# A change to a kernel

A Trainium2 kernel in Tile. Each change is traced through the code before it is run; then its result is given, and at the end why.

## The inputs

From the reference program:

~~~python
D_MODEL = 1024
BATCH = 1
SEQ = 128
DEPTH = 1
DEC_BATCH = 1
DEC_SEQ = 512
PAST_LEN = 128
GRID_W = 64
NA_HEADS = 8
HEAD_DIM = 64
NA_WIDTH = NA_HEADS * HEAD_DIM
WIN_R = 8
WIN_C = 16
ROPE_BASE = 10000.0
DN_HEADS = 8
DN_DK = 64
DN_DV = 64
DN_QK_WIDTH = DN_HEADS * DN_DK
DN_V_WIDTH = DN_HEADS * DN_DV
DN_CONV_CH = 2 * DN_QK_WIDTH + DN_V_WIDTH
CONV_W = 5
CHUNK = 64
D_FF = 4 * D_MODEL
N_MOD = 6
EPS = 1e-6
NEG_INF = -1e30
IN_SIZES = (NA_WIDTH, NA_WIDTH, NA_WIDTH, DN_CONV_CH, 2 * DN_HEADS, 2 * DN_HEADS, DN_V_WIDTH, D_MODEL, D_MODEL)
IN_COLS = 3 * NA_WIDTH + DN_CONV_CH + 4 * DN_HEADS + DN_V_WIDTH + 2 * D_MODEL
kernel_name = 'neighbourhood_deltanet_flow_step'
_drawn_inputs = setup_inputs
def setup_inputs(seed: int = 0) -> dict:
    key = jax.random.key(seed)
    ks = jax.random.split(key, 24)
    f32 = jnp.float32
    def nrm(k, shape, s):
        return jax.random.normal(k, shape, f32) * s
    dt = jnp.exp(jax.random.uniform(ks[16], (DEPTH, 2, DN_HEADS), f32, math.log(1e-3), math.log(1e-1)))
    return {
        'x_prompt': nrm(ks[0], (BATCH, SEQ, D_MODEL), 1.0),
        'x_sample': nrm(ks[1], (DEC_BATCH, DEC_SEQ, D_MODEL), 1.0),
        'c': nrm(ks[2], (DEC_BATCH, D_MODEL), 1.0),
        'cache_na_k': nrm(ks[3], (DEC_BATCH, DEPTH, NA_HEADS, PAST_LEN, HEAD_DIM), 1.0),
        'cache_na_v': nrm(ks[4], (DEC_BATCH, DEPTH, NA_HEADS, PAST_LEN, HEAD_DIM), 1.0),
        'state_delta': nrm(ks[5], (DEC_BATCH, DEPTH, 2, DN_HEADS, DN_DK, DN_DV), DN_DK ** -0.5),
        'c_ctx': nrm(ks[6], (D_MODEL,), 1.0),
        'w_ada': nrm(ks[7], (DEPTH, D_MODEL, N_MOD * D_MODEL), 0.5 * D_MODEL ** -0.5),
        'b_ada': nrm(ks[8], (DEPTH, N_MOD * D_MODEL), 0.02),
        'norm_pre1': 1.0 + nrm(ks[9], (DEPTH, D_MODEL), 0.05),
        'norm_post1': 1.0 + nrm(ks[10], (DEPTH, D_MODEL), 0.05),
        'norm_pre2': 1.0 + nrm(ks[11], (DEPTH, D_MODEL), 0.05),
        'norm_post2': 1.0 + nrm(ks[12], (DEPTH, D_MODEL), 0.05),
        'w_in': nrm(ks[13], (DEPTH, D_MODEL, IN_COLS), D_MODEL ** -0.5),
        'conv_w': nrm(ks[14], (DEPTH, CONV_W, DN_CONV_CH), CONV_W ** -0.5),
        'a_log': jnp.log(jax.random.uniform(ks[15], (DEPTH, 2, DN_HEADS), f32, 1.0, 16.0)),
        'dt_bias': dt + jnp.log(-jnp.expm1(-dt)),
        'dn_norm': 1.0 + nrm(ks[17], (DEPTH, DN_DV), 0.05),
        'na_rpb': nrm(ks[18], (DEPTH, NA_HEADS, 2 * WIN_R - 1, 2 * WIN_C - 1), 0.02),
        'w_ao': nrm(ks[19], (DEPTH, NA_WIDTH, D_MODEL), NA_WIDTH ** -0.5),
        'w_do': nrm(ks[20], (DEPTH, DN_V_WIDTH, D_MODEL), DN_V_WIDTH ** -0.5),
        'w_out': nrm(ks[21], (DEPTH, D_MODEL, D_MODEL), D_MODEL ** -0.5),
        'w_ff1': nrm(ks[22], (DEPTH, D_MODEL, D_FF), D_MODEL ** -0.5),
        'w_ff2': nrm(ks[23], (DEPTH, D_FF, D_MODEL), D_FF ** -0.5),
    }
def setup_inputs(seed=0):
    import zlib
    import numpy as np
    out = dict(_drawn_inputs(seed))
    spreads = {}
    factors = {'norm_post1': 3.523,
     'norm_pre2': 3.638,
     'norm_post2': 4.072,
     'dn_norm': 3.936,
     'na_rpb': 200.0,
     'cache_na_k': 2.699}
    for name, (base, spread) in spreads.items():
        noise = np.random.default_rng([zlib.crc32(name.encode()), seed]).standard_normal(out[name].shape)
        drawn = base * np.exp(spread * noise) if base else spread * noise
        out[name] = __import__('jax').numpy.asarray(drawn.astype(out[name].dtype))
    for name, factor in factors.items():
        out[name] = (out[name] * factor).astype(out[name].dtype)
    return out
~~~

## The kernel

This version passes the check below. Parts that the changes do not touch are left out, as marked.

~~~python
from contextlib import ExitStack
import numpy as np
import concourse.bass as bass
import concourse.tile as tile
from concourse import mybir
from concourse._compat import with_exitstack
F32 = mybir.dt.float32
F32R = mybir.dt.float32r
BF16 = mybir.dt.bfloat16
I32 = mybir.dt.int32
AF = mybir.ActivationFunctionType
ALU = mybir.AluOpType
AX = mybir.AxisListType
PSUM = bass.MemoryType.PSUM
P = 128
D = 1024
KT = 8
T = 640
HP = 4
EPS = 1e-6
NEG = -1e30
TILES = [(0, 128), (128, 128), (256, 128), (384, 128), (512, 128)]
HALVES = [(0, 320), (320, 320)]
FILL = ("qv", "vqmqmqmqmqmqmqmgmgagagagagagagaggagggggg")
PAIRS = [(0, 0), (1, 4), (2, 3), (3, 2), (4, 1)]
_CW = {}
# ... lines 27 to 29 left out
    same = (p[:, None] // 64) == (p[None, :] // 64)
# ... lines 31 to 65 left out
_CONST = _const_arrays()
def _rope_tables():
# ... lines 68 to 72 left out
    for half, pp in ((0, pos // 64), (1, pos % 64)):
# ... lines 74 to 79 left out
    return np.concatenate([np.tile(cos, (2, 1)), np.tile(sin, (2, 1))], 1).astype(np.float32)
@with_exitstack
def body(ctx: ExitStack, tc: tile.TileContext, I, O, dbg=None):
    nc = tc.nc
    dbg = dbg or {}
    V, S, G, PE = nc.vector, nc.scalar, nc.gpsimd, nc.tensor
    def dump(name, ap):
        if name in dbg:
            nc.sync.dma_start(dbg[name], ap)
    cpool = ctx.enter_context(tc.tile_pool(name="cpool", bufs=1))
    wpool = ctx.enter_context(tc.tile_pool(name="wpool", bufs=4))
    pp = ctx.enter_context(tc.tile_pool(name="pp", bufs=2, space=PSUM))
    def ps_mm():
        return pp.tile([P, 512], F32, tag="mm", name="ps_mm", bufs=2)
    def ps_tp():
        return pp.tile([P, 512], F32, tag="tp", name="ps_tp", bufs=2)
    def ps_tb():
        return pp.tile([P, 512], F32, tag="tb", name="ps_tb", bufs=1)
    tcnt = [0]
    def ps_t3():
        tcnt[0] += 1
        return ps_tp() if tcnt[0] % 3 else ps_tb()
    def ps_st(i):
        return pp.tile([P, 512], F32, tag=f"st{i}", name=f"ps_st{i}", bufs=1)
    cst = [cpool.tile([P, _CONST[0].shape[1]], F32, tag="cst", name="cst"), None]
    nc.scalar.dma_start(cst[0], I["consts0"])
    def C(n):
        i, o, w = _CW[n]
        return cst[i][:, o : o + w]
    ident = C("ident")
    idb = cpool.tile([P, 128], BF16, tag="idb", name="idb")
    V.tensor_copy(idb, ident)
    negb = cpool.tile([P, 3, 64], BF16, tag="negb", name="negb")
# ... lines 113 to 115 left out
    def newton_rsqrt(pool, x, n, tag, post=1.0):
        y = pool.tile([P, n], F32, tag=tag + "y", name=tag + "y")
        t = pool.tile([P, n], F32, tag=tag + "t", name=tag + "t")
        i = pool.tile([P, n], I32, tag=tag + "i", name=tag + "i")
        V.tensor_scalar(i, x.bitcast(I32), 1, None, op0=ALU.logical_shift_right)
        V.tensor_scalar(y.bitcast(I32), i, -1.0, float(0x5F3759DF), op0=ALU.mult, op1=ALU.add)
        for it in range(3):
            V.scalar_tensor_tensor(t, y, -0.5, y, op0=ALU.mult, op1=ALU.mult)
            V.tensor_tensor(t, t, x, op=ALU.mult)
            V.scalar_tensor_tensor(y, t, 1.5, y, op0=ALU.add, op1=ALU.mult)
        if post != 1.0:
            V.tensor_scalar(y, y, post, None, op0=ALU.mult)
        return y
# ... lines 129 to 132 left out
    def load_raw(src, pool=None, tag="raw"):
        if raw3[0] and tag == "raw":
            raw3[1] += 1
            if raw3[1] % 3 == 0:
                pool, tag = (raw3[0], 1), "raw3"
        pool = pool or (rawp if tag == "raw" else (wpool, 4))
        raw = pool[0].tile([P, 1024], F32, tag=tag, name="raw", bufs=pool[1])
        with tc.issue_after(behind[0]) if behind else ExitStack():
            lastd[0] = nc.sync.dma_start(raw, src).ins
        return raw
    def split(raw, kt, n, pool=None, eng=V):
        pool = pool or wpool
        hi = pool.tile([P, 1024], F32R, tag="whi", name="whi")
        lo = pool.tile([P, 1024], F32R, tag="wlo", name="wlo")
        S.copy(hi, raw)
        eng.tensor_tensor(lo, raw, hi.bitcast(F32), op=ALU.subtract)
        return [x.rearrange("p (k n) -> p k n", k=kt) for x in (hi, lo)]
    def load_w(src, kt, n, pool=None, eng=V):
        return split(load_raw(src), kt, n, pool, eng)
    def load_tok(src, n, pool=None):
        kt = 1024 // n
        res = []
        for i in range(src.shape[-1] // 1024):
            hi, lo = load_w(src[:, i * 1024 : i * 1024 + 1024], kt, n, pool)
            res += [(hi[:, j], lo[:, j]) for j in range(kt)]
        return res
    def mm3(out, pairs):
        n = len(pairs)
        for i, (ah, al, bh, bl) in enumerate(pairs):
            PE.matmul(out, ah, bh, start=(i == 0), stop=False)
            PE.matmul(out, ah, bl, start=False, stop=False)
            PE.matmul(out, al, bh, start=False, stop=(i == n - 1))
    csl = cpool.tile([P, KT, 32], F32, tag="csl", name="csl")
    b_ada = cpool.tile([P, 48], F32, tag="b_ada", name="b_ada")
    npre = cpool.tile([P, 16], F32, tag="npre", name="npre")
    mod1 = cpool.tile([P, 2, 8, 2], F32, tag="mod1", name="mod1")
    mod2 = cpool.tile([P, 2, 8, 2], F32, tag="mod2", name="mod2")
    g_d = tc.dram_tile([2, 2, D], F32, name="g_d")
    with tc.tile_pool(name="small0", bufs=1) as sp0:
        c2 = sp0.tile([P, 16], F32, tag="c2", name="c2")
# ... lines 173 to 175 left out
        th0 = sp0.tile([P, 16], F32, tag="th0", name="th0")
# ... lines 177 to 180 left out
    def ada_rows(c, pool):
        raws = [load_raw(I["w_ada"][c, :, i * 1024 : i * 1024 + 1024]).rearrange("p (k n) -> p k n", k=4) for i in range(2)]
        return ada_mul(raws, pool)
    def ada_mul(raws, pool):
        ps = ps_mm()
        for k in range(KT):
            g = k % 4
            PE.matmul(ps[32 * g : 32 * g + 32, :256], csl[:, k, :], raws[k // 4][:, g, :],
                      start=(k < 4), stop=(k >= 4), tile_position=(0, 32 * g))
        rows = pool.tile([P, 256], F32, tag="gth", name="adarow", bufs=3)
        S.copy(rows, ps[:, :256])
        return rows
    def ada_cols(rows, kk, dst, bcol, nsel, pool):
        pc = ps_mm()
        for i in range(2):
            PE.matmul(pc[:, 2 * i : 2 * i + 2], rows[:, i * 128 : i * 128 + 128], C("sel"), start=True, stop=True)
        V.tensor_scalar(dst[:, 0, kk], pc[:, 0:2], b_ada[:, bcol + kk : bcol + kk + 1], None, op0=ALU.add)
        t = pool.tile([P, 2], F32, tag="adat", name="adat", bufs=2)
        V.tensor_scalar(t, pc[:, 2:4], b_ada[:, bcol + 8 + kk : bcol + 9 + kk], 1.0, op0=ALU.add, op1=ALU.add)
        V.tensor_scalar(dst[:, 1, kk], t, npre[:, nsel * 8 + kk : nsel * 8 + kk + 1], None, op0=ALU.mult)
    def ada_gate(rows, which, j, pool, gb, gn):
        pc = ps_mm()
        PE.matmul(pc[:2, :256], C("sel"), rows, start=True, stop=True)
        V.tensor_tensor(gb, gb, pc[:2, :256], op=ALU.add)
        V.tensor_tensor(gb, gb, gn, op=ALU.mult)
        nc.sync.dma_start(g_d[which, :, j * 256 : j * 256 + 256], gb)
    def gate_bcast(which, pool):
        gB = pool.tile([P, 2, D], F32, tag="gB", name="gB", bufs=1)
        for r in range(2):
            nc.scalar.dma_start(gB[:, r], g_d[which, r : r + 1, :].to_broadcast([P, D]))
        return gB
    hctx = ExitStack()
    hpool = hctx.enter_context(tc.tile_pool(name="hpool", bufs=1))
    hhi = hpool.tile([P, KT, T], F32R, tag="hhi", name="hhi")
    hlo = hpool.tile([P, KT, T], F32R, tag="hlo", name="hlo")
    gctx = ExitStack()
    gp = gctx.enter_context(tc.tile_pool(name="gp", bufs=3, side="right", reuse_waits="tile"))
    rctx = ExitStack()
    tk = rctx.enter_context(tc.tile_pool(name="tk", bufs=1))
    ba = tk.tile([P, 5, 32], F32, tag="ba", name="ba")
    kqS = tk.tile([P, 2, HP, 644], F32, tag="kqS", name="kqS")
    kt = tk.tile([P, 5, 512], F32, tag="kt", name="kt")
    xa = [tk.tile([P, 2, 640], F32, tag=f"xa{i}", name=f"xa{i}") for i in range(2)]
    beta = tk.tile([P, 5, 16], F32, tag="beta", name="beta")
    E4 = tk.tile([P, 4, 5, 8], F32, tag="E4", name="E4")
    bp = tk.tile([P, 5, 16], F32, tag="bp", name="bp")
    EgS = tk.tile([P, 10, 2, 4], F32, tag="EgS", name="EgS")
    SX = tk.tile([P, 10, 5, 8], F32, tag="SX", name="SX")
    rq2 = tk.tile([P, 10, 8], F32, tag="rq2", name="rq2")
    z_d = tc.dram_tile([P, 5, 512], F32, name="z_d")
# ... lines 231 to 236 left out
    cv = cvx.enter_context(tc.tile_pool(name="cv", bufs=1, side="right", reuse_waits="tile"))
    rawp[:] = [cv, 4]
    n1 = _CW["rl"][1]
    cst[1] = cv.tile([P, n1], F32, tag="cst1", name="cst1")
    dnw = cv.tile([P, 512], F32, tag="dnw", name="dnw")
    ab = cv.tile([P, 64], F32, tag="ab", name="ab")
    cw = cv.tile([P, 60], F32, tag="cw", name="cw")
    with tc.tile_pool(name="xp", bufs=1, side="right") as xp:
# ... lines 245 to 249 left out
        with tc.manual_schedule(engines={mybir.EngineType.SP}):
# ... lines 251 to 253 left out
            ss = xp.tile([P, 5, 2], F32, tag="ss", name="ss")
            for a, b in ((0, 2), (2, 4), (4, 5)):
                for t in range(a, b):
                    for i in range(2):
                        sq = xp.tile([P, 512], F32, tag="xsq", name="xsq", bufs=2)
                        S.activation(sq, xh[i][:, t], AF.Square, accum_out=ss[:, t, i : i + 1])
                ms = xp.tile([P, 2], F32, tag="ms", name="ms", bufs=2)[:, : b - a]
# ... lines 261 to 277 left out
            AHEAD = 2
            for kk in range(KT + AHEAD):
# ... lines 280 to 289 left out
                hf = xp.tile([P, T], F32, tag="sq", name="hf", bufs=3)
                for r, sl in ((0, slice(0, 128)), (1, slice(128, 640))):
                    S.activation(hhi[:, k, sl], xT[k][:, sl], AF.Identity,
                                 scale=mod1[:, 1, k, r : r + 1], bias=mod1[:, 0, k, r : r + 1])
                    V.tensor_scalar(hf[:, sl], xT[k][:, sl], mod1[:, 1, k, r : r + 1], mod1[:, 0, k, r : r + 1],
                                    op0=ALU.mult, op1=ALU.add)
                V.tensor_tensor(hlo[:, k], hf, hhi[:, k].bitcast(F32), op=ALU.subtract)
                for t in range(5):
# ... lines 298 to 301 left out
                    PE.matmul(zps[t], al, bh, start=False, stop=(k == KT - 1))
            nc.sync.dma_start(cst[1], I["consts1"][:, :n1])
            nc.sync.dma_start(dnw, I["dn_norm_b"])
            nc.sync.dma_start(ab[:, 0:32], I["a_dt"])
            nc.sync.dma_start(cw, I["conv_c"])
    dump("hhi", hhi.bitcast(F32))
    dump("hlo", hlo.bitcast(F32))
    def tok_pairs(t, w):
        a, n = TILES[t]
        return [(hhi[:, k, a : a + n], hlo[:, k, a : a + n], *w[k]) for k in range(KT)]
    def feat_pairs(whi, wlo, half):
        a, w = HALVES[half]
        return [(whi[:, k], wlo[:, k], hhi[:, k, a : a + w], hlo[:, k, a : a + w]) for k in range(KT)]
    TS = [0] + [132 + 128 * t for t in range(4)]
    rawp[:] = [cv, 4]
    behind.append(lastd[0])
    for t in range(5):
        ps = zps[t]
        zz = cv.tile([P, 512], F32, tag="zz", name="zz", bufs=2)
        zt = cv.tile([P, 512], F32, tag="zt", name="zt", bufs=2)
        S.activation(zt, ps, AF.Tanh, scale=0.5)
        V.scalar_tensor_tensor(zz, zt, 1.0, ps, op0=ALU.add, op1=ALU.mult)
        G.tensor_tensor(zz, zz, dnw, op=ALU.mult)
        nc.scalar.dma_start(z_d[:, t], zz)
    wba = cv.tile([P, KT, 32], F32, tag="wba", name="wba")
    with tc.issue_after(lastd[0]):
        nc.sync.dma_start(wba, I["w_ba"])
    baT = cv.tile([P, T], F32, tag="baT", name="baT")
    for half in range(2):
# ... lines 331 to 345 left out
    t1 = cv.tile([P, 5, 16], F32, tag="t1", name="t1")
    t2 = cv.tile([P, 5, 16], F32, tag="t2", name="t2")
    t3 = cv.tile([P, 5, 16], F32, tag="t3", name="t3")
# ... lines 349 to 359 left out
    po = cv.tile([P, 5, 16], F32, tag="po", name="po")
# ... lines 361 to 366 left out
    gg = cv.tile([P, 5, 16], F32, tag="gg", name="gg")
# ... lines 368 to 387 left out
    for d, m in enumerate(("m_le", "m_ge")):
# ... lines 389 to 394 left out
        for i in range(3):
# ... lines 396 to 402 left out
            for par in range(2):
                nc.sync.dma_start(ai_d[5 * d : 5 * d + 5, i, par].rearrange("m h t -> h m t"), pos[:, :, 64 * par : 64 * par + 64])
            nc.sync.dma_start(aj_d[5 * d : 5 * d + 5, i].rearrange("m h t -> h m t"), neg)
    rls = tk.tile([P, 2, 640], F32R, tag="xa0", name="rls")
    rls = [rls[0:32, d] for d in range(2)]
# ... lines 408 to 410 left out
    cb = cbx.enter_context(tc.tile_pool(name="cb", bufs=1, side="right", reuse_waits="tile"))
    SF, SB = [cb.tile([P, 5, 5, 8], F32, tag=n, name=n) for n in ("SF", "SB")]
# ... lines 413 to 415 left out
    vsc = cb.tile([P, 2, 5, 8], F32, tag="vsc", name="vsc")
    cvb = [cb.tile([P, 648], F32, tag=f"cvb{i}", name=f"cvb{i}") for i in range(2)]
# ... lines 418 to 421 left out
    ss = cb.tile([P, 5, 8], F32, tag="ss", name="ss")
    vT = cb.tile([P, HP, 644], F32, tag="vT", name="vT")
    o, _ = _CW["h0"][1:]
    halves2 = cst[1][:, o + 127 : o + 129]
    for x in range(3):
        sT = (kqS[:, 1], kqS[:, 0], vT)[x]
        pss = ps_tb() if x == 0 else None
        for hp in range(HP):
# ... lines 430 to 438 left out
            y = cb.tile([P, 644], F32, tag="y", name="y", bufs=2)
# ... lines 440 to 443 left out
            ty = cb.tile([P, 644], F32, tag="ty", name="ty", bufs=1)
            S.activation(ty, y, AF.Tanh, scale=0.5)
            V.scalar_tensor_tensor(sT[:, hp], ty, 1.0, y, op0=ALU.add, op1=ALU.mult)
            if x == 0:
                s2 = cb.tile([P, 644], F32, tag="s2", name="s2", bufs=2)
# ... lines 449 to 451 left out
        for t in range(5) if x else ():
# ... lines 453 to 455 left out
            if x == 2:
                for d in range(2):
                    vs = cb.tile([P, 644], F32, tag=("s2", "y")[d], name="vs", bufs=2)[:, :512]
# ... lines 459 to 461 left out
            else:
                S.copy(kt[:, t], ps)
                s2 = cb.tile([P, 644], F32, tag="s2", name="s2", bufs=2)[:, :512]
                S.activation(s2, ps, AF.Square)
                V.tensor_reduce(ss[:, t], s2.rearrange("p (h d) -> p h d", h=8), axis=AX.X, op=ALU.add)
        if x < 2:
            s4 = cb.tile([P, 40], F32, tag="s4", name="s4")
            V.tensor_scalar(s4, ss.rearrange("p t h -> p (t h)") if x else pss[:, :40], 4 * EPS, None, op0=ALU.add)
            rs = newton_rsqrt(cb, s4, 40, "l2", post=(0.0625 if x == 0 else 1.0)).rearrange("p (t h) -> p t h", t=5)
            if x == 0:
                for y in (SF, SB):
                    G.tensor_copy(y[:, :, 4], rs)
                continue
            bb = bp.rearrange("p t (e h) -> p e t h", e=2)
            for d in range(2):
                G.tensor_tensor(bb[:, d], beta[:, :, 8 * d : 8 * d + 8], rs, op=ALU.mult)
            V.tensor_scalar(vsc[:, 1], bb[:, 1], 0.5, None, op0=ALU.mult)
            V.scalar_tensor_tensor(vsc[:, 0], s4.rearrange("p (t h) -> p t h", t=5), 0.5, rs, op0=ALU.mult, op1=ALU.mult)
            for d in range(2):
                G.tensor_tensor(bb[:, d], bb[:, d], rs, op=ALU.mult)
            G.tensor_copy(SF[:, :, 0], bb[:, 0])
            G.tensor_tensor(SF[:, :, 1], bb[:, 0], E4[:, 1], op=ALU.mult)
            G.tensor_tensor(SB[:, :, 2], bb[:, 1], E4[:, 2], op=ALU.mult)
            for par in range(2):
                sl = slice(64 * par, 64 * par + 64)
                G.tensor_copy(SX[sl, par : par + 9 : 2], SF[sl])
                G.tensor_copy(SX[sl, 1 - par], SB[sl, 0])
                G.tensor_copy(SX[sl, 3 - par : 10 - par : 2][:, ::-1], SB[sl, 1:5])
            V.scalar_tensor_tensor(rq2, SX[:, :, 4], 4.0 / 64, SX[:, :, 4], op0=ALU.mult, op1=ALU.mult)
    cbx.close()
# ... lines 492 to 497 left out
    dp = dpx.enter_context(tc.tile_pool(name="dp", bufs=1, side="right", reuse_waits="tile"))
    dn = dctx.enter_context(tc.tile_pool(name="dn", bufs=1, reuse_waits="tile"))
    rawp[:] = [gp, 2]
    kx = tk.tile([P, 2, 640], F32, tag="xa1", name="kx")
    KQb = [[dn.tile([P, 512], F32, tag=f"KQ{d}{i}", name=f"KQ{d}{i}") for d in range(2)] for i in range(2)]
    KQb.append([kx.rearrange("p a c -> p (a c)")[:, 512 * d : 512 * d + 512] for d in range(2)])
    YZb = [[dn.tile([P, 512], F32, tag=f"YZ{d}{i}", name=f"YZ{d}{i}") for i in range(2)] for d in range(2)]
# ... lines 505 to 507 left out
    def bch(ap):
        return ap.unsqueeze(2).to_broadcast([P, 8, 64])
    def h8(ap):
        return ap.rearrange("p (h d) -> p h d", h=8)
    def tmp(name):
        return dp.tile([P, 512], F32, tag="tmp", name=name, bufs=2)
    def transpose4(src, out, ps=None):
        ps = ps_tp() if ps is None else ps
        for hp in range(HP):
            PE.transpose(ps[:, hp * 128 : hp * 128 + 128], src[:, hp * 128 : hp * 128 + 128], ident)
        S.copy(out.rearrange("p a b -> p (a b)"), ps)
    def decay(rl, neg, ps, scale=1.0):
        PE.matmul(ps, rl[0:30, 0:128], rl[0:30, 128:640], start=True, stop=False)
        PE.matmul(h8(ps), idb, negb[:, neg].unsqueeze(1).to_broadcast([P, 8, 64]), start=False, stop=True)
        Dm = tmp("Dm")
        S.activation(Dm, ps, AF.Exp, scale=scale)
        return Dm
    def hq_view(ap):
        return ap.rearrange("p (a q d) -> p q a d", a=4, q=2)
    HS = [slice(0, 64), slice(64, 128)]
    def grams(m):
        res = [ps_tp().rearrange("p (i a d) -> p i a d", i=2, a=4) for hq in range(2)]
        for hp in range(HP):
            for par in range(2):
                a = TS[m] + 64 * par
                for hq, hs in enumerate(HS):
                    PE.matmul(res[hq][HS[par], :, hp], kqS[hs, 0, hp, a : a + 64], kqS[hs, :, hp, a : a + 64], start=True, stop=True)
        return res
    QD = [slice(32 * i, 32 * i + 32) for i in range(4)]
    seen = set()
    gr_d = tc.dram_tile([4, P, 1024], F32, name="gr_d")
    def prep(mf, mb, buf):
        U = dp.tile([P, 2, 512], F32, tag="U", name="U", bufs=2)
        KQD = [KQb[buf % 3][d] for d in range(2)]
# ... lines 542 to 547 left out
        gst = [dp.tile([P, 2, 2, 4, 64], F32, tag="gst", name="gst", bufs=2) for d in range(2)]
        for d, m in ((0, mf), (1, mb)):
            if m in seen:
                nc.sync.dma_start(gst[d].rearrange("p q i a d -> p (q i a d)"), gr_d[m - 1])
        yield
        def times(out, i, D, d):
            for hq in range(2):
                V.tensor_tensor(hq_view(out)[:, hq], gr[hq][:, i], hq_view(D)[:, hq], op=ALU.mult)
        for d, m in ((0, mf), (1, mb)):
# ... lines 557 to 559 left out
            DB = tmp("DB")
# ... lines 561 to 566 left out
            if gr is None or mf != mb:
                if known:
                    gr = [gst[d][:, hq] for hq in range(2)]
                else:
                    gr = grams(m)
                    if mf != mb:
                        for hq in range(2):
                            S.copy(gst[d][:, hq], gr[hq])
                        nc.sync.dma_start(gr_d[m - 1], gst[d].rearrange("p q i a d -> p (q i a d)"))
            def rest(d=d, Dm=Dm, DB=DB):
                times(U[:, d], 0, DB, d)
                times(KQD[d], 1, Dm, d)
                if d == 1:
                    elims.append(eliminate(U, pr))
            later(0, "post", rest)
            yield
        flat = lambda t: t.rearrange("p u c -> p (u c)")
        Yp, Zp = pr["Yp"], pr["Zp"]
        pg_ = ps_tb()
# ... lines 586 to 591 left out
        Gm = dp.tile([P, 16, 32], F32, tag="Gm", name="Gm")
# ... lines 593 to 600 left out
        Zp = dp.tile([P, 16, 32], F32, tag="Zq", name="Zq")
# ... lines 602 to 610 left out
        Gm = dp.tile([P, 16, 32], F32, tag="Gm", name="Gm")
# ... lines 612 to 632 left out
    def eliminate(U, pr):
        U5 = U.rearrange("p d (h b c) -> p b (d h) c", h=8, b=4)
        Ud = dp.tile([P, 16, 16], F32, tag="Ud", name="Ud")
# ... lines 636 to 639 left out
        Y = dp.tile([P, 16, 16], F32, tag="Yd", name="Yd")
        V.tensor_copy(Y, C("i16").unsqueeze(2).to_broadcast([P, 16, 16]))
        yield
        for q in range(15, 0, -1):
            w = 16 - q
            tq = dp.tile([P, 16, 16], F32, tag="tq", name="tq")
# ... lines 646 to 650 left out
        pr["Yp"] = Yp = dp.tile([P, 16, 32], F32, tag="Yp", name="Yp", bufs=2)
        pr["Zp"] = Zp = dp.tile([P, 16, 32], F32, tag="Zp", name="Zp")
# ... lines 653 to 656 left out
    def halves(si, m):
        a = si % 2
        return [(slice(64 * a, 64 * a + 64), m[0]), (slice(64 - 64 * a, 128 - 64 * a), m[1])]
    def rhs(si, m):
        r = dn.tile([P, 512], F32, tag="r", name="r", bufs=2)
        for d, (sl, mm) in enumerate(halves(si, m)):
            nc.sync.dma_start(r[sl], vs_d[d, mm, sl])
        return r
    def step(si, n, r, st, first, last=False):
        m = PAIRS[n]
        St = st[0]
        hv = halves(si, m)
        ts = [h[0] for h in hv]
        fx = [SX[:, si, i] for i in range(5)]
        def bhq(f, hq):
            return f[:, hq::2].unsqueeze(2).to_broadcast([P, 4, 64])
        if St is not None:
# ... lines 674 to 680 left out
            qS = dn.tile([P, 512], F32, tag="qS", name="qS", bufs=1)
            for h in range(8):
                hold[1] = S.activation(qS[:, 64 * h : 64 * h + 64], ps[h % 2][:, 1, h // 2], AF.Copy, scale=fx[3][:, h : h + 1]).ins
            kS = dn.tile([P, 512], F32, tag="kS", name="kS", bufs=1)
# ... lines 685 to 687 left out
        ot = dn.tile([P, 512], F32, tag="ot", name="ot", bufs=2)
        if not first:
            for sl, mm in hv:
                nc.sync.dma_start(ot[sl], o_d[mm, sl])
        if St is not None:
            yield
# ... lines 694 to 699 left out
        if not last:
            vd = dn.tile([P, 512], F32, tag="vd", name="vd", bufs=1)
            V.tensor_tensor(h8(vd), h8(pv), bch(fx[1]), op=ALU.mult)
        vn = dn.tile([P, 512], F32, tag="vn", name="vn", bufs=1)
        V.tensor_tensor(h8(vn), h8(pv), bch(fx[0]), op=ALU.mult)
        if not last:
            Sn = dn.tile([P, 2, HP, 64], F32, tag="S", name="S", bufs=2)
# ... lines 707 to 737 left out
        if first:
            for sl, mm in hv:
                later(0, "end", lambda mm=mm, sl=sl: nc.sync.dma_start(o_d[mm, sl], ot[sl]))
        else:
            finish_o(ot, hv, fx[4], rq2[:, si])
    def finish_o(ot, hv, rq, rq2):
        zt = dn.tile([P, 512], F32, tag="fzt", name="fzt")
        for sl, mm in hv:
            nc.sync.dma_start(zt[sl], z_d[sl, mm])
        def squares():
            fz = dn.tile([P, 512], F32, tag="kS", name="fz")
            S.activation(fz, ot, AF.Square)
            later(0, "end", lambda: norms(fz))
        def norms(fz):
            s8 = dn.tile([P, 8], F32, tag="fs8", name="fs8", bufs=2)
            V.tensor_reduce(s8, h8(fz), axis=AX.X, op=ALU.add)
            V.tensor_tensor(s8, s8, rq2, op=ALU.mult)
            V.tensor_scalar(s8, s8, EPS, None, op0=ALU.add)
            rs = newton_rsqrt(dn, s8, 8, "fo")
            V.tensor_tensor(rs, rs, rq, op=ALU.mult)
            later(1, "end", lambda: product(rs))
        def product(rs):
            V.tensor_tensor(h8(zt), h8(zt), bch(rs), op=ALU.mult)
            V.tensor_tensor(ot, ot, zt, op=ALU.mult)
            later(1, "mid", turned)
        def turned():
            oT = dn.tile([P, HP, 128], F32, tag="fzt", name="oT")
            transpose4(ot, oT, ps_tb())
            later(0, "end", lambda: store(oT))
        def store(oT):
            for sl, mm in hv:
                a = TILES[mm][0]
                nc.sync.dma_start(od_d[:, :, a + sl.start : a + sl.stop].rearrange("a p t -> p a t"), oT[:, :, sl])
        later(1, "mid", squares)
    class Unit:
        def __init__(self, ch, i):
            self.ch, self.i, self.extra = ch, i, []
            self.src = I[dict(v="w_v", q="w_qk", g="w_gate")[ch]][i]
        def load(self):
            self.raw = [load_raw(self.src[:, b * 1024 : b * 1024 + 1024]) for b in range(self.src.shape[-1] // 1024)]
        def cast(self):
            self.w = [[wpool.tile([P, 1024], F32R, tag=t, name=t) for t in ("whi", "wlo")] for _ in self.raw]
            for raw, (hi, lo) in zip(self.raw, self.w):
                S.copy(hi, raw)
        def sub(self):
            for raw, (hi, lo) in zip(self.raw, self.w):
                V.tensor_tensor(lo, raw, hi.bitcast(F32), op=ALU.subtract)
            kt = 4 if self.ch == "v" else 8
            self.w = [[x.rearrange("p (k n) -> p k n", k=kt) for x in w] for w in self.w]
        def group(self, g):
            if self.ch == "v":
                return tok_pairs(g, [(w[0][:, j], w[1][:, j]) for w in self.w for j in range(4)]), 256
            return feat_pairs(*self.w[0], g), 320
        def out(self, g, ps, n):
            ch, i = self.ch, self.i
            y = gp.tile([P, 320], F32, tag="gth", name="gth")[:, :n]
# ... lines 794 to 807 left out
            for t, w in to:
                later(0, "end", lambda t=t, w=w: nc.sync.dma_start(t, y[:, :w]))
        def run(self):
            for g in range(5 if self.ch == "v" else 2):
                pairs, n = self.group(g)
                ps = ps_mm()[:, :n]
                for k, (ah, al, bh, bl) in enumerate(pairs):
                    PE.matmul(ps, ah, bh, start=(k == 0), stop=False)
                    PE.matmul(ps, ah, bl, start=False, stop=False)
                    PE.matmul(ps, al, bh, start=False, stop=(k == KT - 1))
                    if k == KT - 1:
                        self.out(g, ps, n)
                    yield 3 * n / 2400
        def load_extra(self):
            self.raws = [[load_raw(I["w_ada"][c, :, b * 1024 : b * 1024 + 1024], tag=t).rearrange("p (k n) -> p k n", k=4)
                          for b, t in enumerate(("whi", "wlo"))] for _, _, c in self.extra]
        def run_extra(self):
            for (ch, i, c), raws in zip(self.extra, self.raws):
                rows = ada_mul(raws, gp)
                if ch == "m":
                    later(1, "mid", lambda: ada_cols(rows, i, mod2, 24, 1, gp))
                else:
                    gn = gp.tile([2, 256], F32, tag="gth", name="gbn", bufs=3)
                    gb = dn.tile([2, 256], F32, tag="gb", name="gb")
                    for j, x in enumerate((gb, gn)):
                        nc.sync.dma_start(x, I["gate_c"][i // 4, i % 4, j])
                    later(1, "mid", lambda: ada_gate(rows, i // 4, i % 4, gp, gb, gn))
                yield 0.9
    def units(kinds):
        res = []
        for ch in kinds:
            i = cnts[ch]
            cnts[ch] += 1
            if ch in "ma":
                res[-1].extra.append((ch, i, (8 if ch == "m" else 16) + i))
            else:
                res.append(Unit(ch, i))
        return res
# ... lines 846 to 848 left out
    now = [0]
    def later(slots, phase, f):
        plan.setdefault((now[0] + slots, phase), []).append(f)
    def do(phase):
        for f in plan.pop((now[0], phase), ()):
            f()
    for u in units(FILL[0]):
# ... lines 856 to 858 left out
        for _ in u.run():
            do("end")
    raw3[0] = dn
    us = units(FILL[1])
    us[0].load()
# ... lines 864 to 868 left out
    def dense():
        for j, u in enumerate(us):
            if j + 1 < len(us):
                us[j + 1].load_extra()
            if j + 3 < len(us):
                us[j + 3].load()
            if j + 1 < len(us):
                us[j + 1].cast()
                later(0, "post", us[j + 1].sub)
            yield from u.run()
            yield from u.run_extra()
    E_ = mybir.EngineType
    with tc.manual_schedule(engines={E_.PE, E_.DVE, E_.Activation, E_.SP}):
        stream = dense()
        def slot(*parts, elim=0, us=2.8):
            for g in parts:
                next(g, None)
            do("mid")
            t = 0
            while t < us:
                c = next(stream, None)
                if c is None:
                    break
                t += c
            do("end")
            for e in range(elim):
                if e == 2:
                    do("post")
                while elims and next(elims[0], 0) == 0:
                    elims.pop(0)
            do("post")
            now[0] += 1
            return t > 0
# ... lines 902 to 904 left out
        for _ in range(3):
            slot(preps[0], us=3.2)
        next(preps[1])
        for _ in range(3):
            slot(preps[1], elim=5, us=3.2)
        slot(elim=4, us=3.2)
        for _ in range(3):
            slot(preps[0], elim=3)
        st = [None]
        r = rhs(0, PAIRS[0])
        for n in range(5):
            P0, P1, P2 = [preps[i] if i < 5 else none for i in (n, n + 1, n + 2)]
            s_ = step(2 * n, n, r, st, n <= 2)
            if n == 0:
                slot(P0, elim=3)
            else:
                slot(s_, P0, elim=1)
            next(P2, None)
            slot(P2, elim=2)
            r = rhs(2 * n + 1, PAIRS[n])
            slot(s_, elim=1)
            slot(P2, elim=2)
            slot(s_, P2)
            s_ = step(2 * n + 1, n, r, st, 0 < n <= 2, n == 4)
            slot(s_, elim=2)
            slot(P1, elim=3)
            if n < 4:
                r = rhs(2 * n + 2, PAIRS[n + 1])
            slot(s_, elim=2)
            if n == 0:
                so, si_ = [x.rearrange("(e k) (a q v) -> q k e a v", e=2, q=2, v=64) for x in (O["st"], I["state"])]
                S0 = dn.tile([P, 2, HP, 64], F32, tag="S", name="S0", bufs=2)
                for d in range(2):
                    for hq, hs in enumerate(HS):
                        nc.sync.dma_start(S0[hs, d], si_[hq, :, d])
            slot(P1, elim=2)
            slot(s_, elim=1)
            if n == 0:
                for d in range(2):
                    for hq, hs in enumerate(HS):
                        nc.sync.dma_start(so[hq, :, d], st[0][hs, d])
                st[0] = S0
            slot(P1, elim=3)
            if n == 3:
                dpx.close()
        raw3[0] = None
        while slot() or plan:
            pass
    dump("od", od_d)
# ... lines 954 to 958 left out
    mb = mctx.enter_context(tc.tile_pool(name="mb", bufs=1, reuse_waits="tile"))
    brh = [None, mb.tile([P, HP, T], F32R, tag="aoh", name="aoh")][::-1]
    brl = [None, mb.tile([P, HP, T], F32R, tag="aol", name="aol")][::-1]
    dop = mb.tile([P, KT, T], F32, tag="dop", name="dop")
    mg = mctx.enter_context(tc.tile_pool(name="mg", bufs=1, reuse_waits="tile"))
    mcx = ExitStack()
    mc = mcx.enter_context(tc.tile_pool(name="mc", bufs=1, reuse_waits="tile"))
    with (
        tc.tile_pool(name="at0", bufs=2, side="right", reuse_waits="tile") as at0,
        tc.tile_pool(name="at", bufs=2, side="right", reuse_waits="tile") as at,
    ):
        def load_vw(hp):
            vw = at.tile([P, 4, 2, 256], F32, tag="vw", name="vw", bufs=1)
            for b in range(4):
                for kt in range(2):
                    nc.scalar.dma_start(vw[:, b, kt], v_rc[4 * kt : 4 * kt + 4, W0[b] : W0[b] + 32, hp * 128 : hp * 128 + 256])
            return vw
# ... lines 976 to 978 left out
        rope = at0.tile([P, 1024], F32, tag="rope", name="rope", bufs=1)
        nc.scalar.dma_start(rope, I["rope"])
        ckT = at0.tile([P, HP, 128], F32, tag="ckT", name="ckT", bufs=1)
        nc.scalar.dma_start(ckT, I["ckT"])
        cvt = at0.tile([P, 512], F32, tag="cvt", name="cvt", bufs=1)
        nc.scalar.dma_start(cvt, I["cv"])
        vctx = at0.tile([P, 512], F32, tag="vctx", name="vctx", bufs=1)
        nc.scalar.dma_start(vctx, v_d[0])
        bias = [at0.tile([P, 384], F32, tag=f"bias{i}", name=f"bias{i}", bufs=1) for i in range(4)]
# ... lines 988 to 991 left out
        for hp in range(HP):
# ... lines 993 to 999 left out
            for mi in range(2):
                x = at0.tile([P, T], F32, tag=f"qk{mi}", name=f"qk{mi}", bufs=(1, 2)[mi])
                nc.scalar.dma_start(x, qk_d[hp, mi])
                xs = at0.tile([P, 512], F32, tag="xs", name="xs", bufs=1)
                V.stream_shuffle(xs, x[:, 128:640], swap)
                V.tensor_tensor(xs, xs, rope[:, 512:1024], op=ALU.mult)
                if mi == 0:
                    qb = at0.tile([P, T], F32, tag="qb", name="qb")
# ... lines 1008 to 1018 left out
            for b in range(5):
# ... lines 1020 to 1034 left out
                for hq, ps in enumerate(sps):
                    h = 2 * hp + hq
                    st = at.tile([P, 8], F32, tag="st", name="st", bufs=4)
                    pr = at.tile([P, 384], F32, tag="pr", name="pr", bufs=3)
                    if b < 4:
# ... lines 1040 to 1045 left out
                        s = at.tile([P, 384], F32, tag="s", name="s")
# ... lines 1047 to 1056 left out
                    pT = at.tile([P, 384], F32, tag="pT", name="pT", bufs=3)
# ... lines 1058 to 1076 left out
    TG = [(0, 3), (3, 5)]
    def by_tile(ap):
        return ap.rearrange("p (t c) -> p t c", c=128)
    octx = ExitStack()
    wo = []
    def load_wo(n, pool):
        for _ in range(n):
            i = len(wo) // 4
            hi, lo = load_w(I["w_out"][i // 2, :, i % 2 * 1024 : i % 2 * 1024 + 1024], 4, 256, pool)
            wo.extend((hi[:, j], lo[:, j]) for j in range(4))
    if True:
        brh[1] = mc.tile([P, HP, T], F32R, tag="doh", name="doh")
        brl[1] = mc.tile([P, HP, T], F32R, tag="dol", name="dol")
        for hp in range(HP):
            raw = mg.tile([P, T], F32, tag="gl", name="oraw", bufs=2)
# ... lines 1092 to 1094 left out
        for i in (1, 0):
            if i == 0:
                mcx.close()
                gctx.close()
                fr = lctx.enter_context(tc.tile_pool(name="fr", bufs=5, side="right", reuse_waits="tile"))
                rawp[:] = [fr, 5]
                mp = lctx.enter_context(tc.tile_pool(name="mp", bufs=1, side="right", reuse_waits="tile"))
                mhi = mp.tile([P, 5, KT, 128], F32R, tag="mhi", name="mhi")
                mlo = mp.tile([P, 5, KT, 128], F32R, tag="mlo", name="mlo")
                woA = octx.enter_context(tc.tile_pool(name="woA", bufs=3, side="right", reuse_waits="tile"))
            for c in range(4):
# ... lines 1106 to 1108 left out
                for mi in range(2):
                    j = 2 * c + mi
                    g = mg.tile([P, T], F32, tag="gl", name="gl", bufs=2)
                    nc.scalar.dma_start(g, gt_d[2 * j + i])
                    for t0, t1 in TG:
                        sl = slice(t0 * 128, t1 * 128)
                        w = (t1 - t0) * 128
                        ps = ps_mm()
                        mm3(ps[:, :w], [(whi[:, k, mi * 128 : mi * 128 + 128], wlo[:, k, mi * 128 : mi * 128 + 128],
                                         brh[i][:, k, sl], brl[i][:, k, sl]) for k in range(HP)])
                        ga, da = g[:, sl], dop[:, j, sl]
                        V.scalar_tensor_tensor(da if i else ga, ga, 1.0, ps[:, :w], op0=ALU.add, op1=ALU.mult)
                        if i == 0:
# ... lines 1122 to 1128 left out
    h2p = lctx.enter_context(tc.tile_pool(name="h2p", bufs=1, reuse_waits="tile"))
    h2f = h2p.tile([P, 5, KT, 128], F32, tag="h2f", name="h2f")
    with (
        octx,
        tc.tile_pool(name="woB", bufs=5, side="right", reuse_waits="tile") as woB,
        tc.tile_pool(name="my", bufs=2, reuse_waits="tile") as my,
    ):
        gB1 = gate_bcast(0, my)
        load_wo(5, woB)
        for t in range(5):
            r = 0 if t == 0 else 1
            x1 = my.tile([P, D], F32, tag="x1", name="x1")
# ... lines 1141 to 1145 left out
            sy = my.tile([P, 8], F32, tag="sy", name="sy")
            xn = my.tile([P, D], F32, tag="xn", name="xn", bufs=2)
# ... lines 1148 to 1153 left out
            xn = my.tile([P, D], F32, tag="xn", name="xn", bufs=2)
            for i in range(2):
                sl = slice(i * 512, i * 512 + 512)
                V.scalar_tensor_tensor(xn[:, sl], py[i], sy[:, 4:5], gB1[:, r, sl], op0=ALU.mult, op1=ALU.mult)
                V.tensor_tensor(x1[:, sl], x1[:, sl], xn[:, sl], op=ALU.add)
            nc.sync.dma_start(x1_d[t], x1)
            s1 = my.tile([P, 8], F32, tag="s1", name="s1")
            xn = my.tile([P, D], F32, tag="xn", name="xn", bufs=2)
# ... lines 1162 to 1177 left out
    fa = lctx.enter_context(tc.tile_pool(name="ffa", bufs=1, reuse_waits="tile"))
    QN = {(0, 0): "c11", (0, 1): "c12", (1, 0): "c21", (1, 1): "c22"}
    def quad(x, kh, th):
        return x[:, :, 4 * kh : 4 * kh + 4, 64 * th : 64 * th + 64]
    def f_tiles():
        return {q: fa.tile([P, 2, 320], F32, tag=n, name=n) for q, n in QN.items()}
    def sm(name, a=None, b=None):
        x = fa.tile([P, 1024], F32, tag="sm", name=name, bufs=4)
        if a is not None:
            G.tensor_tensor(x, a, b, op=ALU.add)
        return x
    def sm_dram(name, a, b):
        x = sm(name)
        nc.sync.dma_start(x, a)
        nc.gpsimd.dma_start(x, b, accum_op=ALU.add)
        return x
    def ps_ff(i):
        return ps_mm() if i < 2 else ps_st(i - 2)
# ... lines 1196 to 1219 left out
        def prod(raw, B, ps, first=True):
            hi, lo = split(raw, 4, 256)
            for s in range(2):
                fs = slice(s * 128, s * 128 + 128)
                for k in range(4):
                    bh, bl = [t[:, k] if len(t.shape) == 3 else t[:, :, k] for t in B]
                    o = ps[s] if len(bh.shape) == 2 else ps[s].rearrange("p (t c) -> p t c", c=64)
                    PE.matmul(o, hi[:, k, fs], bh, start=(first and k == 0), stop=False, skip_group_check=not first)
                    PE.matmul(o, hi[:, k, fs], bl, start=False, stop=False, skip_group_check=not first)
                    PE.matmul(o, lo[:, k, fs], bh, start=False, stop=(k == 3), skip_group_check=not first)
        def so_far(out, ps):
            for s in range(2):
                S.copy(out[:, s], ps[s])
        def add(out, a, ps):
            for s in range(2):
                V.tensor_tensor(out[:, s], a[:, s], ps[s], op=ALU.add)
        def done(out, op=ALU.min):
            V.scalar_tensor_tensor(out, out, 0.0, out, op0=op, op1=ALU.mult)
# ... lines 1238 to 1262 left out
    def fsplit(hi, lo, x, eng=V, neg=False):
        if neg:
            S.mul(hi, x, -1.0)
            V.scalar_tensor_tensor(lo, x, -1.0, hi.bitcast(F32), op0=ALU.mult, op1=ALU.subtract)
        else:
            S.copy(hi, x)
            eng.tensor_tensor(lo, x, hi.bitcast(F32), op=ALU.subtract)
    def fprompt(c, tl):
        for (fh, th), x in c.items():
            fsplit(*[y[:, 2 * fh : 2 * fh + 2, 64 * th : 64 * th + 64] for y in tl], x[:, :, 0:64])
        return tl
    def fops(c, eng=G):
        res = {"pr": fprompt(c, [fa.tile([P, 4, 128], F32R, tag="pr" + n, name="pr" + n, bufs=2) for n in "hl"])}
        def op(name, x, neg=False):
            tl = [fa.tile([P, 2, 256], F32R, tag=name + n, name=name + n) for n in "hl"]
            fsplit(*tl, x, neg=neg)
            res[name] = tl
# ... lines 1280 to 1292 left out
    def w2(g, kh, nh):
        return I["w_ff2"][2 * g + nh, :, kh * 1024 : kh * 1024 + 1024]
    def w2_raw(g, kh, nh):
        return load_raw(w2(g, kh, nh))
    def collect(dst, ps, first):
        if first:
            S.copy(dst, ps)
        else:
            V.tensor_tensor(dst, dst, ps, op=ALU.add)
# ... lines 1302 to 1307 left out
        def banks():
            return [ps_tb(), ps_st(2)]
        def prod(name, w, ps, dst, first=True, new=False):
            for pair in range(2):
                for k in range(2):
                    ah, al = [t[:, k, pair * 128 : pair * 128 + 128] for t in f[name]]
                    PE.matmul(ps[pair], ah, w[0][:, k], start=(first and k == 0), stop=False, skip_group_check=not first)
                    PE.matmul(ps[pair], ah, w[1][:, k], start=False, stop=False, skip_group_check=not first)
                    PE.matmul(ps[pair], al, w[0][:, k], start=False, stop=(k == 1), skip_group_check=not first)
                collect(R[dst][:, pair], ps[pair], new and g == 0)
        def prompt(n, w0, w1):
            ps = ps_tb()
            mm3(ps, [(f["pr"][0][:, 2 * i + k], f["pr"][1][:, 2 * i + k], w[0][:, k], w[1][:, k])
                     for i, w in enumerate((w0, w1)) for k in range(2)])
            collect(R[4][:, n], ps, g == 0)
# ... lines 1323 to 1340 left out
    tpl = tctx.enter_context(tc.tile_pool(name="tpl", bufs=1, side="right", reuse_waits="tile"))
    q11, q12, q21, q22 = [quad(h2f, *q) for q in ((0, 0), (0, 1), (1, 0), (1, 1))]
    TT = []
    for i, (o, a, b) in enumerate(((q11, q12, q11), (q12, q22, q12), (q22, q22, q11), (q21, q22, q21))):
        if i < 3:
            th = [tpl.tile([P, 4, 320], F32R, tag=f"T{i}{n}", name=f"T{i}{n}") for n in "hl"]
# ... lines 1347 to 1353 left out
    TT = [TT[0], TT[2], TT[1]]
    for g in range(1, 8):
        c = ff1(g)
        if g == 1:
            R = h2p.tile([P, 5, 2, 512], F32, tag="h2f", name="R")
            R = [R[:, i] for i in range(5)]
        if g == 7:
            fl = [x.rearrange("p t k c -> p (t k c)") for x in
                  (mp.tile([P, 5, KT, 128], F32R, tag=n, name="f7") for n in ("mhi", "mlo"))]
# ... lines 1363 to 1371 left out
    with tc.tile_pool(name="fin", bufs=2, side="right", reuse_waits="tile") as fin_:
        gB2 = gate_bcast(1, fin_)
        w = {(kh, nh): split(w2_raw(7, kh, nh), 2, 512) for nh in range(2) for kh in range(2)}
        for blk in (None, (0, 0), (1, 0), (0, 1), (1, 1)):
# ... lines 1376 to 1385 left out
            x1 = fin_.tile([P, D], F32, tag="x1", name="x1")
# ... lines 1387 to 1395 left out
            sq = fin_.tile([P, D], F32, tag="xn", name="fsq2")
            s1 = fin_.tile([P, 8], F32, tag="fs1", name="fs1")
# ... lines 1398 to 1410 left out
_OUT = {"y": (5, P, D), "kc": (HP, P, 128), "vc": (P, 512), "st": (P, 512)}
def _layout(i):
# ... lines 1413 to 1420 left out
    def tiles(w, kt, n):
        N = w.shape[1]
        return w.reshape(kt, P, N // n, n).transpose(2, 1, 0, 3).reshape(N // n, P, kt * n)
# ... lines 1424 to 1445 left out
    a["dn_norm_b"] = np.broadcast_to(np.tile(i["dn_norm"][0], 8), (P, 512))
# ... lines 1447 to 1469 left out
def kernel(**inputs):
# ... lines 1471 to 1474 left out
    arrays, I, O = {}, {}, {}
    for n, v in a.items():
        arrays[f"in_{n}_dram"] = v
        I[n] = nc.dram_tensor(f"in_{n}_dram", v.shape, mybir.dt.from_np(v.dtype), kind="ExternalInput").ap()
    for n, s in _OUT.items():
        O[n] = nc.dram_tensor(f"out_{n}_dram", s, F32, kind="ExternalOutput").ap()
# ... lines 1481 to 1495 left out
~~~

## The check

Each version is built for the chip and then run in the instruction-level simulator with its race detector on. The run must end, and the outputs must be finite and agree with the reference within bounds. A version can fail by a data race, a semaphore race, a deadlock, NaN or inf, wrong values, a read of memory that it has not written, or a refusal by the build. The simulator fills memory that was never written with NaN and refuses most reads of bytes that still belong to an earlier tile. Tile gives a tile its slot at its first write; tiles of one tag take their slots in the order in which the code first writes them, while other ready work may be reordered; a deadlock over slots is found when the kernel is built.

## Change 1, to the kernel above

~~~diff
--- before.py
+++ after.py
@@ -741,22 +741,22 @@
         else:
             finish_o(ot, hv, fx[4], rq2[:, si])
     def finish_o(ot, hv, rq, rq2):
-        zt = dn.tile([P, 512], F32, tag="fzt", name="fzt")
-        for sl, mm in hv:
-            nc.sync.dma_start(zt[sl], z_d[sl, mm])
         def squares():
+            zt = dn.tile([P, 512], F32, tag="fzt", name="fzt")
+            for sl, mm in hv:
+                nc.sync.dma_start(zt[sl], z_d[sl, mm])
             fz = dn.tile([P, 512], F32, tag="kS", name="fz")
             S.activation(fz, ot, AF.Square)
-            later(0, "end", lambda: norms(fz))
-        def norms(fz):
+            later(0, "end", lambda: norms(fz, zt))
+        def norms(fz, zt):
             s8 = dn.tile([P, 8], F32, tag="fs8", name="fs8", bufs=2)
             V.tensor_reduce(s8, h8(fz), axis=AX.X, op=ALU.add)
             V.tensor_tensor(s8, s8, rq2, op=ALU.mult)
             V.tensor_scalar(s8, s8, EPS, None, op0=ALU.add)
             rs = newton_rsqrt(dn, s8, 8, "fo")
             V.tensor_tensor(rs, rs, rq, op=ALU.mult)
-            later(1, "end", lambda: product(rs))
-        def product(rs):
+            later(1, "end", lambda: product(rs, zt))
+        def product(rs, zt):
             V.tensor_tensor(h8(zt), h8(zt), bch(rs), op=ALU.mult)
             V.tensor_tensor(ot, ot, zt, op=ALU.mult)
             later(1, "mid", turned)
@@ -920,15 +920,17 @@
             else:
                 slot(s_, P0, elim=1)
             next(P2, None)
-            slot(P2, elim=2)
+            if n < 3:
+                slot(P2, elim=2)
             r = rhs(2 * n + 1, PAIRS[n])
             slot(s_, elim=1)
-            slot(P2, elim=2)
+            if n < 3:
+                slot(P2, elim=2)
             slot(s_, P2)
             s_ = step(2 * n + 1, n, r, st, 0 < n <= 2, n == 4)
             slot(s_, elim=2)
-            slot(P1, elim=3)
             if n < 4:
+                slot(P1, elim=3)
                 r = rhs(2 * n + 2, PAIRS[n + 1])
             slot(s_, elim=2)
             if n == 0:
@@ -937,14 +939,16 @@
                 for d in range(2):
                     for hq, hs in enumerate(HS):
                         nc.sync.dma_start(S0[hs, d], si_[hq, :, d])
-            slot(P1, elim=2)
+            if n < 4:
+                slot(P1, elim=2)
             slot(s_, elim=1)
             if n == 0:
                 for d in range(2):
                     for hq, hs in enumerate(HS):
                         nc.sync.dma_start(so[hq, :, d], st[0][hs, d])
                 st[0] = S0
-            slot(P1, elim=3)
+            if n < 4:
+                slot(P1, elim=3)
             if n == 3:
                 dpx.close()
         raw3[0] = None
~~~

### Trace

1. The diff, hunk by hunk.
 - `finish_o`: `zt` (tag `fzt`, pool `dn`, one slot) and its two loads from `z_d` move into `squares`. `zt` is now passed through `norms` to `product`.
 - Main loop, P2: both `slot(P2, elim=2)` run only for n < 3.
 - Main loop, P1: `slot(P1, elim=3)`, `slot(P1, elim=2)` and the last `slot(P1, elim=3)` run only for n < 4.
 - No shape, PSUM tag or pool size changes. Names and arguments: `zt` reaches `product` as an argument, and `turned` and `store` do not use it.

2. Which generators lose a call? P2 is `preps[n + 2]`, which is `none` for n = 3 and 4. P1 is `preps[n + 1]`, which is `none` for n = 4. So no `prep` loses a `next`. What disappears from each slot is its phases "mid", "end" and "post", its share of the dense stream, its elimination steps, and one tick of `now`. That leaves three things to count.

3. Which steps call `finish_o`? `first` is `n <= 2` for step 2n and `0 < n <= 2` for step 2n+1. The finishing steps are therefore 1, 6, 7, 8 and 9. Each step gets three `next` calls (step 0 gets two), so `finish_o` falls in the last of them. Part of `step` is left out, but its calls keep their number and order.

4. The one slot of `fzt`, with new ticks counted from step 6's last part.
 - Tick 0: finish 6. Tick 1: "mid" `squares` writes zt6, "end" `norms`. Tick 2: "end" `product`. Tick 3: "mid" `turned` writes oT6, "end" `store`.
 - n = 3 keeps its P1 slots (ticks 2, 4 and 6). Step 7 runs at 1, 3 and 5 and finishes at 5. zt7 is written at 6, product7 is at 7, oT7 and its store at 8.
 - n = 4: step 8 runs at 7, 8 and 9 and finishes at 9. zt8 is written at 10, product8 is at 11, oT8 and its store at 12.
 - Step 9 runs at 10, 11 and 12 and finishes in the parts of tick 12. zt9 is written at tick 13 in "mid".
 The first writes run zt6, oT6, zt7, oT7, zt8, oT8, zt9, each after the previous tile's last reader in program order.

5. Does step 9 collide at tick 12? Slot parts run before `do("mid")`. With the load left in `finish_o`, zt9 would precede oT8. Now `later(1, "mid", squares)` puts it at tick 13, after `later(0, "end", lambda: store(oT))` of tick 12. The load waits for a store already issued on SP, so nothing later is waited for. Tile carries the completion wait; issue order on the queue is not relied on.

6. Who writes `zt` before it is read? The two loads cover `sl` 0:64 and 64:128 through `halves`, so all 128 partitions are filled. They precede `product` by a tick and are tracked as its producer. A late load only stalls DVE. `z_d` was filled long before, outside this loop.

7. Tag `kS`, one slot, is shared by `fz` and the step's `kS`. `squares` still falls one tick after each finish. After step 6 that is step 7's first slot and after step 8 it is step 9's first slot, with no removed slot in between. After step 7 it is the kept P1 slot. After step 9 it is the drain loop. The order of first writes in this tag is therefore unaltered.

8. Tag `ot`, two slots. ot8 needs ot6 gone: its last reader, turned6, is at tick 3 and step 8 starts at 7. ot9 needs ot7 gone: turned7 is at tick 8 and step 9 starts at 10. The `fo` statistics have one slot: `norms` at ticks 1, 6, 10 and 13, `product` at 2, 7, 11 and 14, so they never overlap. `fs8` has two.

9. PSUM in `turned`: `ps_tb()` has one bank. turned8 now falls at tick 12. The last `preps` piece runs at tick 7, so no prep holds that bank then. turned7 at tick 8 also follows that piece. Tile orders same-bank accesses between engines.

10. Is elimination finished before its prep needs it? `Yp, Zp = pr["Yp"], pr["Zp"]` runs at the first P1 part of iteration n. For n = 3 this is `preps[4]`. Its P2 takes four `next` calls in n = 2, so `elims.append` happens in the "post" of `slot(s_, P2)`. (The left-out lines of `prep` must hold the fourth yield, or the passing prologue could not work for `preps[1]`.)
 - Rest of n = 2: 2 + 3 + 2 + 2 + 1 + 3 = 13 steps.
 - n = 3 before: 1 + 2 + 1 + 2 + 0 + 2 = 8, so 21 in all.
 - n = 3 now: 1 + 1 + 0 + 2 = 4, so 17 in all.
 `preps[2]` and `preps[3]` keep 21, since n < 3 keeps its slots. `preps[3]` has 19 steps before `preps[4]` is queued.

11. Are 17 enough? `eliminate` shows one `yield`, then `for q in range(15, 0, -1)`, then `pr["Yp"] = ...`. With one yield per q that makes 16 yields, and the 17th `next` runs on past the last one to the assignments. The 17th is the second elimination step of `slot(s_, elim=2)`, just before `slot(P1, elim=3)`. That is exactly sufficient. Lines 636 to 639, 646 to 650 and 653 to 656 are left out, so a further yield cannot be excluded; the prologue allows up to 5 + 5 + 5 + 4 = 19. An extra yield would show as a missing key, or as a `Yp` read before it is filled. Nothing printed shows one.

12. Elimination after that: n = 4 queues none, and `preps[4]` is the last. Dropping `elim` there loses nothing.

13. The dense stream. Seven slots fewer means more of it may run after `raw3[0] = None`, in `while slot() or plan`. A unit's weight load there would use only tag `raw` with two slots, while `us[j + 3].load()` keeps up to three raws pending. Could SP block for ever? A third load would wait for the cast and `sub` of the oldest raw. Those are on ACT and DVE and depend on SP loads issued earlier, on `whi`/`wlo` slots freed by earlier PE runs, and on at most one or two `gth` outputs out of three slots. No such chain returns to the waiting load. Most loads run three units ahead and finish earlier anyway.

14. `dpx.close()` stays at the end of n = 3, after the same prep calls. `rhs` calls keep their order, with two slots for `r`. The drain loop runs until `plan` is empty, so the chain of step 9 completes and its rows reach `od_d`.

15. Weighing. The tightened `fzt` slot is the riskiest new access, and `later(1, "mid", squares)` closes it by placing zt9 after oT8's store. The remaining doubt is the 17-step elimination count, which the printed structure meets without slack. No fault is established, so the version is expected to pass, with a build-time or unwritten-read failure as the alternative.

Verdict before the run: it passes the check (chance of passing: 75 in 100).

### Result

The version passed the check.

## Why change 1 passed

A near version deadlocked:

~~~text
DeadlockException: Deadlock detected!
Tile qk1_7677 (needed by I-7678, InstDMACopy from kernel.py::1006) is waiting for a slot of tag 'qk1' (without tag= or offset=, a tile's tag is its name) of pool 'at0' (bufs=2); all of that tag's slots are held by qk1_7226, qk1_7447.
Tile ps_tp_7278 (needed by I-7280, InstMatmult from kernel.py::1032) is waiting for a slot of tag 'tp' of pool 'pp' (bufs=2); all of that tag's slots are held by ps_tp_7233, ps_tp_7234.
Tile qk0_7889 (needed by I-7890, InstDMACopy from kernel.py::1006) is waiting for a slot of tag 'qk0' (without tag= or offset=, a tile's tag is its name) of pool 'at0' (bufs=1); all of that tag's slots are held by qk0_7668.
[cut]
~~~

From that version to this one:

~~~diff
--- before.py
+++ after.py
@@ -742,12 +742,12 @@
             finish_o(ot, hv, fx[4], rq2[:, si])
     def finish_o(ot, hv, rq, rq2):
-        zt = dn.tile([P, 512], F32, tag="fzt", name="fzt")
-        for sl, mm in hv:
-            nc.sync.dma_start(zt[sl], z_d[sl, mm])
         def squares():
+            zt = dn.tile([P, 512], F32, tag="fzt", name="fzt")
+            for sl, mm in hv:
+                nc.sync.dma_start(zt[sl], z_d[sl, mm])
             fz = dn.tile([P, 512], F32, tag="kS", name="fz")
             S.activation(fz, ot, AF.Square)
-            later(0, "end", lambda: norms(fz))
-        def norms(fz):
+            later(0, "end", lambda: norms(fz, zt))
+        def norms(fz, zt):
             s8 = dn.tile([P, 8], F32, tag="fs8", name="fs8", bufs=2)
             V.tensor_reduce(s8, h8(fz), axis=AX.X, op=ALU.add)
@@ -756,6 +756,6 @@
             rs = newton_rsqrt(dn, s8, 8, "fo")
             V.tensor_tensor(rs, rs, rq, op=ALU.mult)
-            later(1, "end", lambda: product(rs))
-        def product(rs):
+            later(1, "end", lambda: product(rs, zt))
+        def product(rs, zt):
             V.tensor_tensor(h8(zt), h8(zt), bch(rs), op=ALU.mult)
             V.tensor_tensor(ot, ot, zt, op=ALU.mult)
~~~

The tight place is tag `fzt`, which has one slot in pool `dn` and is shared by `zt` and `oT`. With the empty slots dropped, the iteration n = 4 runs step 8 at ticks 7 to 9 and step 9 at 10 to 12, counting step 6's last part as 0. `turned` of step 8 falls in "mid" of tick 12. Now `later(1, "mid", squares)` puts step 9's `zt` at tick 13, after `store(oT)` of tick 12. First writes therefore run zt8, oT8, zt9.

The near version has the same dropped slots but loads `zt` in `finish_o`, which runs among tick 12's parts, before `do("mid")`. The order becomes zt8, zt9, oT8. The `S.copy` into oT8 waits for zt9 to be released by `product`. That needs the `S.activation(fz, ot, AF.Square)` of step 9, which stands behind the same copy in ACT's order, fixed by `manual_schedule`. This is a cycle.

The message names only `qk1`, `ps_tp` and `qk0`, tiles of the later attention part, and is cut; they are likely what was left stuck behind ACT. Only the place of the load differs between the two versions. The deciding rule comes from the check: tiles of one tag are first written in code order. The lockstep on ACT comes from the code.

On a chip. No chip run of this version is shown, and a pass in the simulator leaves that open.

The trace in hindsight. The forecast was right. Steps 4 and 5 decided it: the tick table recounts correctly, and step 5 names the near version's hazard, "zt9 would precede oT8", though it does not follow that order round the ACT cycle. The other counts hold: seven slots removed, and 13 + 4 = 17 elimination steps against 21 before. Steps 7, 10 and 11 rest on left-out lines of `step`, `prep` and `eliminate`; step 13's "up to three raws pending" is an estimate. The pass settles that 17 steps suffice and that the longer drain of the dense stream does not block when built.

To carry over. When empty slots are removed from a hand-ordered software pipeline, recount the tick of each first write in every one-slot tag shared by two stages, and check that no later item's tile comes before an earlier item's last one where the later tile's release needs work that stands behind that last tile's write in an engine's fixed order.
